# A change to a kernel

A Trainium2 kernel in raw Bass. Each change is traced through the code before it is run; then its result is given, and at the end why.

## The inputs

From the reference program:

~~~python
D_MODEL = 1024
BATCH = 1
SEQ = 512
DEPTH = 1
EPS = 1e-6
N_MOD = 6
CONV_WIDTH = D_MODEL
CONV_KERNEL = 31
MLSTM_HEADS = 4
MLSTM_HEAD_DIM = D_MODEL // MLSTM_HEADS
MLSTM_WIDTH = MLSTM_HEADS * MLSTM_HEAD_DIM
QK_CONV = 4
CHUNK = 64
D_FF = ((8 * D_MODEL + 3 * 256 - 1) // (3 * 256)) * 256
N_GLU = 2 * CONV_WIDTH
N_QK = 2 * MLSTM_WIDTH
N_V = MLSTM_WIDTH
N_O = MLSTM_WIDTH
N_IF = 2 * MLSTM_HEADS
N_MERGE = 2 * D_MODEL
N_IN = N_GLU + N_QK + N_V + N_O + N_IF + N_MERGE
IN_SPLITS = (N_GLU, N_GLU + N_QK, N_GLU + N_QK + N_V, N_GLU + N_QK + N_V + N_O,
             N_GLU + N_QK + N_V + N_O + N_IF)
F_BIAS_OFFSET = N_GLU + N_QK + N_V + N_O + MLSTM_HEADS
DEPTH_2 = 2
N_MEM = 256
HEAD_DIM = 64
MIX_WIDTH = 3 * D_MODEL // 4
MIX_HEADS = MIX_WIDTH // HEAD_DIM
MEM_HEADS = 4
MEM_WIDTH = MEM_HEADS * HEAD_DIM
NSA_KV_GROUPS = 4
NSA_GROUP_SIZE = MIX_HEADS // NSA_KV_GROUPS
KV_WIDTH = NSA_KV_GROUPS * HEAD_DIM
CMP_BLOCK = 32
CMP_STRIDE = 16
SEL_BLOCK = 64
def setup_inputs(seed=0):
    out = dict(first_inputs(seed))
    for name, value in second_inputs(seed + 1).items():
        if name != "x":
            out[name + "_2"] = value
    return out
def setup_inputs(seed=0):
    import zlib
    import numpy as np
    out = dict(_drawn_inputs(seed))
    spreads = {}
    factors = {'conv_dw_b': 8.0,
     'conv_ln_g': 3.247,
     'conv_ln_b': 8.0,
     'b_conv_pw': 8.0,
     'qk_conv_b': 8.0,
     'mlstm_norm_g': 4.103,
     'norm_mem_2': 8.0,
     'rw_w2_2': 25.33,
     'rw_k_k_2': 23.325,
     'rw_lnx_w_2': 11.818,
     'rw_lnx_b_2': 28.792,
     'nsa_gate_b_2': 4.764,
     'nsa_cmp_pos_2': 2.706,
     'rw_k_a_2': 3.319,
     'rw_r_k_2': 2.669}
    for name, (base, spread) in spreads.items():
        noise = np.random.default_rng([zlib.crc32(name.encode()), seed]).standard_normal(out[name].shape)
        drawn = base * np.exp(spread * noise) if base else spread * noise
        out[name] = __import__('jax').numpy.asarray(drawn.astype(out[name].dtype))
    for name, factor in factors.items():
        out[name] = (out[name] * factor).astype(out[name].dtype)
    return out
~~~

## The kernel

This version passes the check below. Parts that the changes do not touch are left out, as marked.

~~~python
from contextlib import ExitStack
import numpy as np
import concourse.bass as bass
from concourse import mybir
P = 128
D = 1024
S = 512
DT = D // P
SLOT_COLS = 256
# ... lines 10 to 16 stand in the diff
MT = 2
HEADS = 12
GROUPS = 4
DH = 64
N_CMP = (S - 32) // 16 + 1
CHUNK = 64
SBUF_END = 224 * 1024
EPS = 1e-6
GN_EPS = 64e-5
BIG = 1.0e30
F32 = mybir.dt.float32
F32R = mybir.dt.float32r
ACT = mybir.ActivationFunctionType
ALU = mybir.AluOpType
AX = mybir.AxisListType
PHASES_LIST = [
    ("ada1", 8, 8),
    ("glu", 8, 8),
    ("qk", 8, 8),
    ("v", 4, 4),
    ("if", 1, 1),
    ("ada2", 16, 16),
    ("pw", 4, 4),
    ("o", 4, 4),
    ("merge", 8, 8),
    ("w_out", 4, 4),
    ("up_a", 22, 22), ("down_a", 12, 4),
    ("memkv0", 2, 2), ("nsa", 11, 11), ("wo0", 4, 4), ("up_b", 22, 22), ("down_b", 12, 4),
    ("memkv1", 2, 2), ("rwkv", 12, 12), ("wo1", 4, 4), ("up_c", 22, 22), ("down_c", 12, 4),
]
def phase_table():
    table, n, u = {}, 0, 0
    for name, slots, units in PHASES_LIST:
        table[name] = (n, u)
        n += slots
        u += units
    return table, n, u
PH, N_SLOTS, N_UNITS = phase_table()
COLS_LIST = [
    ("c", 8), ("b_ada", 48), ("norm_mix_g", 8), ("b_glu", 16), ("b_qk", 16), ("b_o", 8), ("b_merge", 16),
    ("b_i", 1), ("b_f", 1), ("conv_w", 8 * TAPS), ("conv_b", 8), ("ln_g", 8), ("ln_b", 8), ("b_pw", 8),
    ("qk_w", 16 * QK_TAPS), ("qk_b", 16), ("mlstm_g", 8), ("ffn_g", 8), ("final_g", 8),
    ("norm1", 16), ("norm_mem", 16), ("norm2", 16), ("final2", 8),
    ("mu", 21), ("w0", 6), ("a0", 6), ("k_k", 6), ("k_a", 6), ("r_k", 6), ("lnx_w", 6), ("lnx_b", 6),
    ("row_gate_b", 36),
    ("ident", P), ("after", P), ("dist", S), ("dist_c", 4 * N_CMP), ("seen_c", 4 * N_CMP),
]
def cols_table():
    table, at = {}, 0
    for name, n in COLS_LIST:
        table[name] = (at, n)
        at += n
    return table, at
CT, N_COLS = cols_table()
# ... lines 71 to 87 left out
def stream_of_weights(a):
# ... lines 89 to 111 left out
    assert len(slots) == N_SLOTS
    return np.stack(slots)
def parameter_columns(a):
# ... lines 115 to 125 left out
    c["conv_w"] = a["conv_dw_w"][0].reshape(TAPS, 8, P).transpose(2, 1, 0).reshape(P, -1)
# ... lines 127 to 152 left out
    for name, n in COLS_LIST:
        assert c[name].shape == (P, n), (name, c[name].shape)
# ... lines 155 to 208 left out
class Kernel:
# ... lines 210 to 216 left out
    def on(self, name, value):
        return self.sem(name), value + SHARED.get(name, (name, 0))[1]
    def col(self, name, j=0, n=1):
        at, width = CT[name]
        return self.cols[:, at + j:at + j + n]
# ... lines 222 to 264 left out
def pool_convolution(k, pool):
    ch = Chain(pool, k.sem("pool_step"))
    pool.wait_ge(*k.on("psum_free", 4 + PH["qk"][1]))
    acc, tap = k.pool_acc[:], k.pool_tap[:]
    for t in range(CONV_POOL, DT):
        for m in range(TAPS):
            src, w = k.aT[:, t, m:m + S], k.col("conv_w", t * TAPS + m)
            if m == 0:
                if t > CONV_POOL:
                    pool.wait_ge(*k.on("conv_pool", t - CONV_POOL))
                ch.link(pool.tensor_scalar(acc, src, w, k.col("conv_b", t), ALU.mult, ALU.add))
                continue
            ch.link(pool.tensor_scalar(tap, src, w, None, ALU.mult))
            if m < TAPS - 1:
                ch.link(pool.tensor_tensor(acc, acc, tap, ALU.add))
            else:
                pool.tensor_tensor(k.aT[:, t, 0:S], acc, tap, ALU.add).then_inc(k.sem("conv_pool"), 1)
# ... lines 282 to 315 left out
def pe_linear(k, pe, phase, rhs, slots=None, first=0, width=S, natural=False,
# ... lines 317 to 320 left out
    def some(count, n, u):
        def body(i):
            for j in range(count[1]):
                pe.wait_ge(*k.on("psum_free", i * 4 + (u + j + 1)))
                pe_slot(k, pe, n, j, i, 4, rhs, width=width, banks=bank_pair(u + j), natural=natural)
        rounds(pe, count[0], body)
# ... lines 327 to 330 left out
    if slots // 4:
        some((slots // 4, 4), n0, u0)
    if slots % 4:
        some((1, slots % 4), n0 + slots // 4 * 4, u0 + slots // 4 * 4)
# ... lines 335 to 342 left out
def pe_stay_warm(k, pe, bank, count):
    for _ in range(count):
        pe.matmul(k.ps[:, bank], k.one[:], k.cols[:, 0:S], start=True, stop=True)
# ... lines 346 to 393 left out
def pe_mean(k, pe, name, src, tiles, width, bank, inv, ready):
    for t in range(tiles):
        ready(t)
        pe.matmul(k.ps[:, bank, 0:width], inv[:], src(t), start=(t == 0), stop=(t == tiles - 1)) \
            .then_inc(k.sem(name), 1)
def act_squares(k, act, name, src, tiles, width, wbuf=0):
    for t in range(tiles):
        if t >= 2:
            act.wait_ge(*k.on(name + "_sum", t - 1))
        act.activation(k.work[:, wbuf + t % 2, 0:width], src(t), ACT.Square).then_inc(k.sem(name + "_sq"), 1)
def pe_squares(k, pe, name, tiles, width, bank, inv, wbuf=0):
    pe_mean(k, pe, name + "_sum", lambda t: k.work[:, wbuf + t % 2, 0:width], tiles, width, bank, inv,
# ... lines 406 to 414 left out
def dve_scale_split(k, dve, name, src, scale, shift, low, high, tiles, width, func_after=False):
    def one(t):
        if t < tiles:
            if t >= 2:
                dve.wait_ge(*k.on(name + "_lo", t - 1))
            dve.scalar_tensor_tensor(k.work[:, 2 + t % 2, 0:width], src(t), scale(t), k.rstd[:, 0:width],
                                     ALU.mult, ALU.mult).then_inc(k.sem(name + "_t"), 1)
    one(0)
    for t in range(tiles):
        one(t + 1)
        dve.wait_ge(*k.on(name + "_hi", t + 1))
        w = k.work[:, 2 + t % 2, 0:width]
# ... lines 427 to 433 left out
def act_scale_split(k, act, name, shift, high, tiles, width, func=None):
    for t in range(tiles):
        act.wait_ge(*k.on(name + "_t", t + 1))
        w = k.work[:, 2 + t % 2, 0:width]
# ... lines 438 to 451 left out
def pcol(k, name, j):
    at, _ = CT[name]
    if isinstance(j, int):
        return k.cols[:, at + j:at + j + 1]
    return k.cols[:, bass.ds(j + at, 1)]
def ml_scores_range(i):
    return i * P, S - i * P
SC_OFF = [0, 512, 896, 1152]
EARLY_ADA = 6
ADA_AFTER = {"scores": (0, 0, 0, 0), "sums": (2, 2, 2, 2), "var": (1, 1, 0, 0)}
ADA_BANKS = (0, 3)
def pe_mlstm(k, pe):
    pe_all_taken(k, pe, "ada2")
    slots = iter(range(16))
    def modulation(count):
        for _ in range(count):
            j = next(slots)
            if j >= 2:
                pe.wait_ge(*k.on("ada_read", j - 1))
            pe_ada_slot(k, pe, PH["ada2"][0] + j, ADA_BANKS[j % 2])
    modulation(EARLY_ADA)
    pe.wait_ge(*k.on("ml_g", 1))
    for i in range(4):
        mm = pe.transpose(k.ps[:, 4, 4 * i:4 * i + 4], k.rows[0:4, 0, i * P:(i + 1) * P],
                          k.col("ident", 0, 4)[0:4, :])
    mm.then_inc(k.sem("ml_gT"), 1)
    pe.wait_ge(*k.on("ml_rows", 1))
    pe.wait_ge(*k.on("sel_landed", 16))
    pe.wait_ge(*k.on("ml_gcol", 1))
    for h in range(ML_HEADS):
        if h:
            pe.wait_ge(*k.on("ml_std", h))
            pe.wait_ge(*k.on("ml_hc", h))
        pe.wait_ge(*k.on("ada_read", EARLY_ADA + sum(sum(v[:h]) for v in ADA_AFTER.values())))
        sel = k.sel[:, h]
        pe.matmul(k.ps[:, 1], sel, k.rows[0:4, 1], start=True, stop=True)
        pe.matmul(k.ps[:, 2], sel, k.rows[0:4, 2], start=True, stop=True).then_inc(k.sem("ml_bc"), 1)
        for i in range(4):
            t0, n = ml_scores_range(i)
            if 4 * h + i >= 2:
                pe.wait_ge(*k.on("ml_sc", 4 * h + i - 1))
            for c in range(2):
                mm = pe.matmul(k.ps[:, 3 + i % 2, 0:n], k.kT[:, 2 * h + c, t0:t0 + P],
                               k.qT[:, 2 * h + c, t0:S], start=(c == 0), stop=(c == 1))
            mm.then_inc(k.sem("ml_S"), 1)
        modulation(ADA_AFTER["scores"][h])
        for i in range(4):
            t0, n = ml_scores_range(i)
            pe.wait_ge(*k.on("ml_sc", 4 * h + i + 1))
            sc = k.scT[:, SC_OFF[i]:SC_OFF[i] + n]
            for e in range(2):
                pe.matmul(k.ps[:, 5 + e, t0:S], k.v[:, i, h * 256 + e * P:h * 256 + (e + 1) * P], sc,
                          start=(i == 0), stop=(i == 3))
            mm = pe.matmul(k.ps[:, 7, t0:S], k.one[:], sc, start=(i == 0), stop=(i == 3))
        mm.then_inc(k.sem("ml_num"), 1)
        modulation(ADA_AFTER["sums"][h])
        if h == ML_HEADS - 1:
            pe.wait_ge(*k.on("conv", CONV_POOL))
            pe.wait_ge(*k.on("conv_pool", DT - CONV_POOL))
            pe_mean(k, pe, "cln_mean", lambda t: k.aT[:, t, 0:S], DT, S, 4, k.inv_d, lambda t: None)
        pe.wait_ge(*k.on("ml_h", 2 * (h + 1)))
        for e in range(2):
            mm = pe.matmul(k.ps[:, 1], k.inv_h[:], k.qT[:, 2 * h + e], start=(e == 0), stop=(e == 1))
        mm.then_inc(k.sem("ml_mean"), 1)
        for e in range(2):
            pe.wait_ge(*k.on("ml_sq", 2 * h + e + 1))
            mm = pe.matmul(k.ps[:, 2], k.inv_h[:], k.work[:, 2 + e], start=(e == 0), stop=(e == 1))
        mm.then_inc(k.sem("ml_var"), 1)
        modulation(ADA_AFTER["var"][h])
def tensor_block1(k, pe):
    pe.wait_ge(*k.on("c_silu", 1))
    pe.wait_ge(*k.on("psum_free", 4))
    for j in range(8):
        if j == 7:
            pe.wait_ge(*k.on("ada1_read", 1))
        pe_ada_slot(k, pe, j, 1 + j % 7)
        if j == 1:
            pe.wait_ge(*k.on("consts", 1))
            pe_squares(k, pe, "n1", DT, S, 0, k.inv_d)
    h = (k.h_hi, k.h_lo)
    pe_linear(k, pe, "glu", h, ready="n1_lo")
    pe_linear(k, pe, "qk", h)
    pe_linear(k, pe, "v", h, width=256, natural=True)
    pe_linear(k, pe, "if", h)
    pe_mlstm(k, pe)
    pe_all_taken(k, pe, "pw")
    pe.wait_ge(*k.on("ml_out", 2 * ML_HEADS))
    pe_squares(k, pe, "cln", DT, S, 1, k.inv_d)
    pe_linear(k, pe, "pw", (k.cs_hi, k.cs_lo), ready="cln_lo")
    pe_linear(k, pe, "o", h)
    pe_linear(k, pe, "merge", h)
    pe_linear(k, pe, "w_out", (k.cs_hi, k.cs_lo), ready="y_lo")
    pe_ffn(k, pe, "a")
def pe_ffn(k, pe, name):
    n = "nf" + name
    pe_all_taken(k, pe, "up_" + name)
    pe_squares(k, pe, n, DT, S, 0, k.inv_d)
    pe_linear(k, pe, "up_" + name, (k.h_hi, k.h_lo), ready=n + "_lo")
    pe_down(k, pe, "down_" + name, (k.hid_hi, k.hid_lo), "hid_lo_" + name)
def act_mlstm_gates(k, act):
    act.wait_ge(*k.on("ml_neg", 1))
    act.activation(k.rows[0:4, 3], k.rows[0:4, 3], ACT.Exp).then_inc(k.sem("ml_exp"), 1)
    act.wait_ge(*k.on("ml_exp", 1))
    act.activation(k.rows[0:4, 3], k.rows[0:4, 3], ACT.Ln, bias=1.0).then_inc(k.sem("ml_ln"), 1)
    act.wait_ge(*k.on("ml_fm", 1))
    act.activation(k.rows[0:4, 2], k.rows[0:4, 2], ACT.Exp).then_inc(k.sem("ml_rows"), 1)
def act_mlstm_heads(k, act):
    for h in range(ML_HEADS):
        act.wait_ge(*k.on("ml_nm", h + 1))
        for i in range(4):
            _, n = ml_scores_range(i)
            if i >= 2:
                act.wait_ge(*k.on("ml_sc", 4 * h + i - 1))
            g = k.gcol[:, 4 * i + h:4 * i + h + 1]
            act.activation(k.work[:, 2 + i % 2, 0:P], k.work[:, 1, i * P:(i + 1) * P], ACT.Exp, bias=g) \
                .then_inc(k.sem("ml_D"), 1)
            if i < 3:
                act.activation(k.work[:, 2 + i % 2, P:n], k.work[:, 0, (i + 1) * P:S], ACT.Exp, bias=g) \
                    .then_inc(k.sem("ml_D"), 1)
        for e in range(2):
            act.wait_ge(*k.on("ml_hc", 2 * h + e + 1))
            act.activation(k.work[:, 2 + e], k.qT[:, 2 * h + e], ACT.Square).then_inc(k.sem("ml_sq"), 1)
        act.wait_ge(*k.on("ml_var", h + 1))
        act.activation(k.std[:], k.ps[:, 2], ACT.Sqrt, bias=k.eps[:, 0:1]).then_inc(k.sem("ml_std"), 1)
def scalar_block1(k, act):
# ... lines 577 to 586 left out
    def glu(i, base, j, bank):
        if j % 2:
            act.wait_ge(*k.on("psum_free", i * 4 + (4 + PH["glu"][1] + j - 1)))
            for e in range(2):
                g = i * 4 + (8 + (j // 2) * 2 + e)
                act.activation(k.work[:, e], k.ps[:, bank + e], ACT.Sigmoid, bias=pcol(k, "b_glu", g)) \
                    .then_inc(k.sem("glu_sig"), 1)
    act_linear(k, act, "glu", glu)
    def qk(i, base, j, bank):
# ... lines 596 to 599 left out
        for e in range(2):
            t = slot_tile(i, base, j, e)
            act.wait_ge(*k.on("qk_conv", i * 8 + (2 * j + e + 1)))
            act.activation(pick(k.qkT, t), k.work[:, e], ACT.Silu).then_inc(k.sem("qk_done"), 1)
# ... lines 604 to 611 left out
    for t in range(DT):
# ... lines 613 to 615 left out
        act.activation(k.work[:, t % 2], k.aT[:, t, 0:S], ACT.Square).then_inc(k.sem("cln_sq"), 1)
# ... lines 617 to 619 left out
    def gate(name, phase):
        def evac(i, base, j, bank):
            for e in range(2):
                act.wait_ge(*k.on("psum_free", i * 4 + (4 + PH[phase][1] + base + j)))
                act.activation(k.work[:, e], k.ps[:, bank + e], ACT.Sigmoid,
# ... lines 625 to 638 left out
        dve.tensor_tensor(low(t), src(t), high(t).bitcast(F32), ALU.subtract).then_inc(k.sem(name + "_lo"), 1)
def act_ffn(k, act, name, shift):
    n = "nf" + name
    u0 = PH["up_" + name][1]
    act.wait_ge(*k.on("psum_free", 4 + u0))
    act_squares(k, act, n, lambda t: k.xT[:, t], DT, S)
    act_std(k, act, n, DT, S, 0)
    act_scale_split(k, act, n, shift, lambda t: k.h_hi[:, t], DT, S)
    def evac(i, base, j, bank):
        if j % 2 == 0:
            for e in range(2):
                if e == 0:
                    act.wait_ge(*k.on("psum_free", i * 4 + (4 + u0 + base + j)))
                act.activation(k.work[:, e], k.ps[:, bank + e], ACT.Silu).then_inc(k.sem("silu_" + name), 1)
        else:
            act.wait_ge(*k.on("psum_free", i * 4 + (4 + u0 + base + j + 1)))
            for e in range(2):
                t = i * 4 + (base + j - 1 + e)
                act.activation(pick(k.hid_hi, t), k.work[:, 2 + e], ACT.Copy).then_inc(k.sem("hid_hi_" + name), 1)
    act_linear(k, act, "up_" + name, evac)
    act_down(k, act, "down_" + name)
def dve_linear(k, dve, phase, evac, slots=None, first=0, chain=None, per=0):
    n0, u0 = PH[phase]
    n0, u0 = n0 + first, u0 + first
    slots = slots or dict((p, s) for p, s, _ in PHASES_LIST)[phase]
    def body(i, base, count):
        for j in range(count):
            dve.wait_ge(*k.on("mm_done", i * 8 + 2 * (n0 + base + j + 1)))
            evac(i, base, j, bank_pair(u0 + base + j))
    if slots // 4:
        if chain:
            chained_rounds(chain, slots // 4, per, lambda i: body(i, 0, 4))
        else:
            rounds(dve, slots // 4, lambda i: body(i, 0, 4))
    if slots % 4:
        body(0, slots // 4 * 4, slots % 4)
def dve_ada_slot(k, dve, ch, n, tile, bank, read, before):
    dve.wait_ge(*k.on("w_low", n + 1))
    if before:
        dve.wait_ge(*k.on(read, before))
    for e in range(2):
        c = e * P
        ins = dve.tensor_tensor_reduce(out=k.diag[:], in0=k.ps[:, bank, c:c + P], in1=k.col("ident", 0, P),
                                       scale=1.0, scalar=0.0, op0=ALU.mult, op1=ALU.add,
                                       accum_out=k.mod[:, tile + e:tile + e + 1])
        if e == 0:
# ... lines 685 to 690 stand in the diff
    def some(self, count):
        k, dve = self.k, self.dve
        for _ in range(min(count, TAPS * CONV_POOL - self.at)):
# ... lines 694 to 700 stand in the diff
                self.ch.link(dve.tensor_scalar(acc, src, w, k.col("conv_b", t), ALU.mult, ALU.add))
            elif m < TAPS - 1:
                self.ch.link(dve.scalar_tensor_tensor(acc, src, w, acc, ALU.mult, ALU.add))
            else:
                dve.scalar_tensor_tensor(k.aT[:, t, 0:S], src, w, acc, ALU.mult, ALU.add) \
                    .then_inc(k.sem("conv"), 1)
class Modulation:
    def __init__(self, k, dve, ch):
        self.k, self.dve, self.ch, self.at = k, dve, ch, 0
    def some(self, count):
        for _ in range(count):
            j = self.at
            dve_ada_slot(self.k, self.dve, self.ch, PH["ada2"][0] + j, 16 + 2 * j, ADA_BANKS[j % 2],
                         "ada_read", j)
            self.at += 1
def dve_mlstm_gates(k, dve, ch, mod):
    R = lambda j: k.rows[0:4, j]
    bank = bank_pair(PH["if"][1])
    n = PH["if"][0]
    dve.wait_ge(*k.on("mm_done", 2 * (n + 1)))
    ch.link(dve.tensor_scalar(R(0), k.ps[0:4, bank], k.col("b_i")[0:4, :], None, ALU.add))
    ch.link(dve.tensor_scalar(R(1), k.ps[0:4, bank + 1], k.col("b_f")[0:4, :], None, ALU.add))
    dve.memset(R(4), 0.0).then_inc(k.sem("psum_free"), 1)
    dve.wait_ge(*k.on("psum_free", 4 + PH["if"][1] + 1))
    dve.scalar_tensor_tensor(R(3), R(1), -1.0, R(1), ALU.mult, ALU.min).then_inc(k.sem("ml_neg"), 1)
    mod.some(2)
    dve.wait_ge(*k.on("ml_ln", 1))
    ch.link(dve.scalar_tensor_tensor(R(3), R(1), 0.0, R(3), ALU.min, ALU.subtract))
    ch.link(dve.tensor_tensor_scan(R(1), R(4), R(3), 0.0, ALU.add, ALU.add))
    dve.tensor_tensor(R(0), R(0), R(1), ALU.subtract).then_inc(k.sem("ml_g"), 1)
    dve.wait_ge(*k.on("ml_g", 1))
    ch.link(dve.tensor_tensor_scan(R(3), R(0), R(4), 0.0, ALU.max, ALU.add))
    ch.link(dve.scalar_tensor_tensor(R(2), R(1), -1.0, R(3), ALU.mult, ALU.subtract))
    dve.tensor_scalar(R(1), R(3), -1.0, None, ALU.mult).then_inc(k.sem("ml_fm"), 1)
    dve.wait_ge(*k.on("ml_fm", 1))
    mod.some(EARLY_ADA - 2)
def dve_mlstm_heads(k, dve, ch, conv, mod):
    dve.wait_ge(*k.on("ml_gT", 1))
    dve.tensor_copy(k.gcol[:], k.ps[:, 4, 0:16]).then_inc(k.sem("ml_gcol"), 1)
    for h in range(ML_HEADS):
        dve.wait_ge(*k.on("ml_bc", h + 1))
        ch.link(dve.tensor_copy(k.work[:, 0], k.ps[:, 1]))
        for i in range(4):
            ins = dve.tensor_tensor(k.work[:, 1, i * P:(i + 1) * P], k.work[:, 0, i * P:(i + 1) * P],
                                    k.col("after", 0, P), ALU.add)
            if i < 3:
                ch.link(ins)
        ins.then_inc(k.sem("ml_nm"), 1)
        nd = 0
        for i in range(4):
            t0, n = ml_scores_range(i)
            nd += 2 if i < 3 else 1
            dve.wait_ge(*k.on("ml_S", 4 * h + i + 1))
            dve.wait_ge(*k.on("ml_D", 7 * h + nd))
# ... lines 755 to 761 stand in the diff
        ch.link(dve.reciprocal(k.work[:, 1], k.work[:, 1]))
        for e in range(2):
# ... lines 764 to 774 stand in the diff
            t = 2 * h + e
# ... lines 776 to 782 stand in the diff
    ch.link(dve.memset(k.aT[:, :, 0:TAPS - 1], 0.0))
    dve.memset(k.qpre[:, :, 0:QK_TAPS - 1], 0.0).then_inc(k.sem("consts"), 1)
    dve.memset(k.mod[:], 0.0).then_inc(k.sem("psum_free"), 4)
    dve.wait_ge(*k.on("psum_free", 4))
    dve.wait_ge(*k.on("cols_landed", 16))
    dve_rstd(k, dve, "n1", S)
    for j in range(8):
        dve_ada_slot(k, dve, ch, j, 2 * j, 1 + j % 7, "ada1_read", j)
    dve.wait_ge(*k.on("ada1_read", 8))
    dve.tensor_tensor(k.mod[:, 0:16], k.mod[:, 0:16], k.col("b_ada", 0, 16), ALU.add) \
        .then_inc(k.sem("psum_free"), 8)
    dve.wait_ge(*k.on("psum_free", 4 + PH["glu"][1]))
    ch.link(dve.scalar_tensor_tensor(k.A[:], k.mod[:, 8:16], 1.0, k.col("norm_mix_g", 0, 8), ALU.add, ALU.mult))
    dve_scale_split(k, dve, "n1", lambda t: k.xT[:, t], lambda t: k.A[:, t:t + 1],
                    lambda t: k.mod[:, t:t + 1], lambda t: k.h_lo[:, t], lambda t: k.h_hi[:, t], DT, S)
    def glu(i, base, j, bank):
        if j % 2:
            for e in range(2):
                t = i * 4 + ((j // 2) * 2 + e)
                dve.wait_ge(*k.on("glu_sig", i * 4 + ((j // 2) * 2 + e + 1)))
                u = PH["glu"][1] + j - 1
                if isinstance(t, int):
                    out = k.aT[:, t, TAPS - 1:TAPS - 1 + S]
                else:
                    out = k.aT[:, bass.ds(t, 1), TAPS - 1:TAPS - 1 + S].rearrange("p a n -> p (a n)")
                ins = dve.scalar_tensor_tensor(out, k.ps[:, bank_pair(u) + e], pcol(k, "b_glu", t),
                                               k.work[:, e], ALU.add, ALU.mult)
                if e:
                    ins.then_inc(k.sem("psum_free"), 2)
    dve_linear(k, dve, "glu", glu)
    dve.wait_ge(*k.on("psum_free", 4 + PH["qk"][1]))
    conv = LongConvolution(k, dve, ch)
    def qk(i, base, j, bank):
        for e in range(2):
            t = slot_tile(i, base, j, e)
            dve.wait_ge(*k.on("qk_pre", i * 8 + (2 * j + e + 1)))
            out = k.work[:, e]
            for m in range(QK_TAPS):
                src, w = k.qpre[:, e, m:m + S], pcol(k, "qk_w", t * QK_TAPS + m)
                if m == 0:
                    ins = dve.tensor_scalar(out, src, w, pcol(k, "qk_b", t), ALU.mult, ALU.add)
                else:
                    ins = dve.scalar_tensor_tensor(out, src, w, out, ALU.mult, ALU.add)
                if m < QK_TAPS - 1:
                    ch.link(ins)
            ins.then_inc(k.sem("qk_conv"), 1)
        dve.memset(k.zero[:], 0.0).then_inc(k.sem("psum_free"), 1)
    n0, u0 = PH["qk"]
    for j in range(8):
        dve.wait_ge(*k.on("mm_done", 2 * (n0 + j + 1)))
        qk(0, 0, j, bank_pair(u0 + j))
        conv.some(8)
    dve.wait_ge(*k.on("row_bv_landed", 16))
    def v(i, base, j, bank):
        for e in range(2):
            c = (base + j) * 256
            ins = dve.tensor_tensor(k.v[:, 2 * e:2 * e + 2, c:c + 256],
                                    k.ps[:, bank + e].rearrange("p (t c) -> p t c", t=2),
                                    k.row_bv2[:, :, c:c + 256], ALU.add)
        ins.then_inc(k.sem("psum_free"), 1)
        conv.some(15)
# ... lines 844 to 850 stand in the diff
    dve.wait_ge(*k.on("ada_read", 16))
    dve.tensor_tensor(k.mod[:, 16:48], k.mod[:, 16:48], k.col("b_ada", 16, 32), ALU.add) \
        .then_inc(k.sem("psum_free"), 16)
    dve.wait_ge(*k.on("cln_mean", DT))
    for t in range(DT):
        dve.tensor_tensor(k.aT[:, t, 0:S], k.aT[:, t, 0:S], k.ps[:, 4], ALU.subtract).then_inc(k.sem("cln_c"), 1)
    dve_rstd(k, dve, "cln", S)
    dve_scale_split(k, dve, "cln", lambda t: k.aT[:, t, 0:S], lambda t: pcol(k, "ln_g", t), None,
                    lambda t: k.cs_lo[:, t], lambda t: k.cs_hi[:, t], DT, S)
    def pw(i, base, j, bank):
        for e in range(2):
            t = 2 * (base + j) + e
            ins = dve.tensor_scalar(k.aT[:, t, 0:S], k.ps[:, bank + e], pcol(k, "b_pw", t), None, ALU.add)
            if e == 0:
                ch.link(ins)
        ins.then_inc(k.sem("psum_free"), 1)
    dve_linear(k, dve, "pw", pw)
    dve.wait_ge(*k.on("psum_free", 4 + PH["o"][1]))
    dve.wait_ge(*k.on("ml_out", 2 * ML_HEADS))
    def o(i, base, j, bank):
        for e in range(2):
            t = 2 * (base + j) + e
            dve.wait_ge(*k.on("sig_o", t + 1))
            ins = dve.tensor_tensor(k.qT[:, t], k.qT[:, t], k.work[:, e], ALU.mult)
            if e == 0:
                ch.link(ins)
        ins.then_inc(k.sem("psum_free"), 1)
    dve_linear(k, dve, "o", o)
    dve.wait_ge(*k.on("psum_free", 4 + PH["merge"][1]))
    def merge(i, base, j, bank):
        for e in range(2):
            t = 2 * j + e
            dve.wait_ge(*k.on("sig_merge", 2 * (base + j) + e + 1))
            if base == 0:
                ins = dve.tensor_tensor(k.aT[:, t, 0:S], k.aT[:, t, 0:S], k.work[:, e], ALU.mult)
            else:
                ch.link(dve.tensor_tensor(k.qT[:, t], k.qT[:, t], k.work[:, e], ALU.mult))
                ins = dve.tensor_tensor(k.qT[:, t], k.qT[:, t], k.aT[:, t, 0:S], ALU.add)
            if e == 0:
                ch.link(ins)
        ins.then_inc(k.sem("psum_free"), 1)
        dve.wait_ge(*k.on("psum_free", 4 + PH["merge"][1] + base + j + 1))
    n0, u0 = PH["merge"]
    for s in range(8):
        dve.wait_ge(*k.on("mm_done", 2 * (n0 + s + 1)))
        merge(0, s // 4 * 4, s % 4, bank_pair(u0 + s))
# ... lines 897 to 915 left out
def dve_ffn(k, dve, ch, name, scale, shift, gain):
# ... lines 917 to 921 left out
    def evac(i, base, j, bank):
        if j % 2 == 0:
            return
        for e in range(2):
            dve.wait_ge(*k.on("silu_" + name, i * 4 + (base + j - 1 + e + 1)))
            ins = dve.tensor_tensor(k.work[:, 2 + e], k.work[:, e], k.ps[:, bank + e], ALU.mult)
# ... lines 928 to 931 left out
        for e in range(2):
            t = i * 4 + (base + j - 1 + e)
            dve.wait_ge(*k.on("hid_hi_" + name, i * 4 + (base + j - 1 + e + 1)))
            dve.tensor_tensor(pick(k.hid_lo, t), k.work[:, 2 + e], pick(k.hid_hi, t).bitcast(F32),
# ... lines 936 to 959 left out
def act_memory(k, act, i, before=None):
# ... lines 961 to 970 left out
def pe_memory(k, pe, i):
    s = str(i)
    pe_all_taken(k, pe, "memkv" + s)
    pe_squares(k, pe, "mem" + s, DT, N_MEM, 0, k.inv_d)
    n0, u0 = PH["memkv" + s]
    m = (k.m_hi, k.m_lo)
    pe.wait_ge(*k.on("psum_free", u0 + 1))
    pe_slot(k, pe, n0, 0, 0, 4, m, width=N_MEM, banks=bank_pair(u0), ready="mem" + s + "_lo")
    pe.wait_ge(*k.on("psum_free", u0 + 2))
    par = (n0 + 1) % 2
    pe.wait_ge(*k.on("w_low", n0 + 2))
    for e in range(2):
        for kt in range(DT):
            for a, (x, w) in enumerate(((k.m_hi, k.w_hi[par]), (k.m_hi, k.w_lo[par]), (k.m_lo, k.w_hi[par]))):
                mm = pe.matmul(k.ps[:, bank_pair(u0 + 1) + e, 0:256], x[:, kt, e * P:(e + 1) * P],
                               w[:, kt, :], start=(kt == 0 and a == 0), stop=(kt == DT - 1 and a == 2))
        mm.then_inc(k.sem("mm_done"), 1)
def dve_memory(k, dve, i):
    s = str(i)
    dve_rstd(k, dve, "mem" + s, N_MEM)
    dve_scale_split(k, dve, "mem" + s, lambda t: k.memT[:, t], lambda t: pcol(k, "norm_mem", 8 * i + t), None,
                    lambda t: k.m_lo[:, t], lambda t: k.m_hi[:, t], DT, N_MEM)
    n0, u0 = PH["memkv" + s]
    for j, dst in enumerate((k.mkT, k.mv)):
        dve.wait_ge(*k.on("mm_done", 2 * (n0 + j + 1)))
        b = bank_pair(u0 + j)
        dve.tensor_copy(dst[:], k.ps[:, b:b + 2, 0:N_MEM]).then_inc(k.sem("psum_free"), 1)
def alibi_slopes():
    eight = [2.0 ** -(i + 1) for i in range(8)]
    more = [2.0 ** (-0.5 * (i + 1)) for i in range(16)][0::2][:HEADS - 8]
    return [float(np.float32(v)) for v in eight + more]
TURN_LAG, VALUE_LAG = 2, 4
def attention_tiles(which):
    tiles, groups = [], []
    for i in range(4):
        for kind in which:
            for h0, n in ((0, 4),) if kind == "mem" else ((0, 6), (6, 6)):
                tiles += [(kind, i, h0 + h, len(groups)) for h in range(n)]
                groups.append((kind, i, h0, n, len(tiles)))
    return tiles, groups
def attention_keys(k, kind, i, h):
    half = slice((h % 2) * DH, (h % 2) * DH + DH)
    if kind == "mem":
        q = k.mq[half, h // 2, i * P:(i + 1) * P]
        return q, k.mkT[half, h // 2, :], N_MEM, [(P, k.mv[:, j, h * DH:(h + 1) * DH]) for j in range(2)]
    g = h // 3
    q = k.nq[half, h // 2, i * P:(i + 1) * P]
    if kind == "cmp":
        return q, k.kcb[half, g * N_CMP:(g + 1) * N_CMP], N_CMP, [(N_CMP, k.vcb[:, g, :])]
    keys, values = (k.kds, k.vs) if kind == "sel" else (k.kdw, k.vw)
    return q, keys[half, g, 0:(i + 1) * P], (i + 1) * P, \
        [(P, values[:, j, g * DH:(g + 1) * DH]) for j in range(i + 1)]
# ... lines 1023 to 1028 stand in the diff
            q, keys, width, _ = attention_keys(k, kind, i, h)
            if step >= 3:
                pe.wait_ge(*k.on("at_neg" + s, step - 2))
            pe.matmul(k.ps[:, step % 3, 0:width], q, keys, start=True, stop=True) \
                .then_inc(k.sem("at_scores" + s), 1)
        t = step - TURN_LAG
        if 0 <= t < n:
            kind, i, h, g = tiles[t]
            _, _, width, _ = attention_keys(k, kind, i, h)
            pe.wait_ge(*k.on("at_exp" + s, t + 1))
            if kind == "cmp":
                pe.wait_ge(*k.on("at_seen" + s, sum(x[0] == "cmp" for x in tiles[:t + 1])))
            if t >= 2:
                pe.wait_ge(*k.on("at_pT" + s, t - 1))
            for j in range(-(-width // P)):
                w = min(P, width - j * P)
                mm = pe.transpose(k.ps[0:w, 3 + t % 2, j * P:(j + 1) * P], k.ap[:, t % 4, j * P:j * P + w],
                                  k.col("ident", 0, P))
            mm.then_inc(k.sem("at_turned" + s), 1)
        t = step - VALUE_LAG
        if t >= 0:
            kind, i, h, g = tiles[t]
            _, _, width, values = attention_keys(k, kind, i, h)
            c = (h - groups[g][2]) * DH
            if c == 0 and g >= 3:
                pe.wait_ge(*k.on("at_group" + s, g - 2))
            pe.wait_ge(*k.on("at_pT" + s, t + 1))
            for j, (rows, v) in enumerate(values):
                mm = pe.matmul(k.ps[:, 5 + g % 3, c:c + DH], k.apT[0:rows, t % 3, j * P:(j + 1) * P], v,
                               start=(j == 0), stop=(j == len(values) - 1))
            mm.then_inc(k.sem("at_out" + s), 1)
def act_attention(k, act, which, s):
    tiles, groups = attention_tiles(which)
    for t, (kind, i, h, g) in enumerate(tiles):
        _, _, width, _ = attention_keys(k, kind, i, h)
        c = h - groups[g][2]
        act.wait_ge(*k.on("at_neg" + s, t + 1))
        if c == 0 and g >= 3:
            act.wait_ge(*k.on("at_group" + s, g - 2))
        p = k.ap[:, t % 4, 0:width]
        act.activation(p, p, ACT.Exp, scale=-1.0, bias=k.amax[:, t % 4:t % 4 + 1],
                       accum_out=k.asum[:, g % 3, c:c + 1]).then_inc(k.sem("at_exp" + s), 1)
def dve_attention(k, dve, ch, which, s):
    tiles, groups = attention_tiles(which)
    n = len(tiles)
    for step in range(n + VALUE_LAG + 1):
        t = step - TURN_LAG
# ... lines 1076 to 1109 left out
def dve_combine(k, dve, ch, s, g, group):
# ... lines 1111 to 1120 left out
    at = (768 if kind == "mem" else h0 * DH) - k.cat_from
    dst = k.cat[:, i, at:at + n * DH]
    if kind in ("mem", "cmp"):
        ins = dve.tensor_tensor(dst.rearrange("p (h d) -> p h d", d=DH), src, wb, ALU.mult)
    else:
        tmp = k.work[:, 0, 0:n * DH]
# ... lines 1127 to 1162 left out
def act_norm_stats(k, act, name, after=None):
# ... lines 1164 to 1191 left out
def tensor_layer0(k, pe):
    pe_all_taken(k, pe, "memkv0")
    pe_squares(k, pe, "fin1", DT, S, 0, k.inv_d)
# ... lines 1195 to 1197 left out
    pe_squares(k, pe, "l0", DT, S, 0, k.inv_d)
# ... lines 1199 to 1303 left out
def rw_orders():
# ... lines 1305 to 1310 left out
    for s in range(SETS):
        for p in range(2):
            pe += [(n, s, p) for n in ("U", "A", "TV", "SS", "BON", "TB", "TK", "AA", "AC", "BC")]
            act += [(n, s, p) for n in ("sgw", "a", "kk2", "W", "Wi", "Wp", "std", "natB", "natK")]
            dve += [(n, s, p) for n in ("kk0", "L", "kp", "rk", "at", "hats", "rt", "natV", "bv", "D", "O", "DT",
# ... lines 1316 to 1340 left out
class Steps:
# ... lines 1342 to 1346 left out
    def done(self, ins, name):
        assert self.ORDERS[self.engine][self.n] == name, (self.engine, self.n, name)
        self.n += 1
        ins.then_inc(self.sem, 1)
    def after(self, engine, name):
        self.eng.wait_ge(self.k.sem("rw_" + engine), self.NUMBER[engine][name])
def chunks(ap):
    return ap.rearrange("p (c n) -> p c n", n=CHUNK)
def pe_small(k, pe, bank, lhs, rhs, transpose=False):
    for c in range(CH):
        for half in HALVES:
            cs = slice(c * CHUNK, (c + 1) * CHUNK)
            out = k.ps[half, bank, cs]
            mm = pe.matmul(out, lhs[half, cs], k.i64[half, :] if transpose else rhs[half, cs],
                           start=True, stop=True)
    return mm
def pe_twofold(k, pe, bank, lhs, rhs):
    for c in range(CH):
        for half in HALVES:
            out = k.ps[half, bank + c // 4, c % 4 * 2 * CHUNK:(c % 4 + 1) * 2 * CHUNK]
            mm = pe.matmul(out.rearrange("p (x n) -> p x n", x=2), lhs[half, c * CHUNK:(c + 1) * CHUNK],
                           rhs(half, c), start=True, stop=True)
    return mm
def twofold(k, bank, x):
    return k.ps[:, bank:bank + 2].rearrange("p b (c x n) -> p (b c) x n", x=2, n=CHUNK)[:, :, x]
def apart(tensor, half, first, second):
    d = second - first
    return tensor[half, first:first + 2 * d].rearrange("p (x m) -> p x m", x=2)[:, :, 0:CHUNK]
def tensor_layer1(k, pe):
    st = Steps(k, "pe", pe)
    pe_memory(k, pe, 1)
    pe_all_taken(k, pe, "rwkv")
    pe_squares(k, pe, "l1", DT, S, 0, k.inv_d)
    pe_linear(k, pe, "rwkv", (k.h_hi, k.h_lo), ready="l1_lo")
    pe_all_taken(k, pe, "wo1")
    pe.wait_ge(*k.on("rw_params", 16 * 4))
    st.after("act", "sig_g")
    for s in range(SETS):
        for p in range(2):
            j = 2 * s + p
            js = slice(j * P, (j + 1) * P)
            if s or p:
                st.after("dve", ("CV", s, 0) if p else ("out", s - 1, 1))
                st.after("act", ("natK", s, 0) if p else ("ystd", s - 1, 1))
            st.done(pe.matmul(k.ps[:, 0], k.wa2[HALVES[0], js], k.zwa[HALVES[0]], start=True, stop=True), ("U", s, p))
            st.done(pe.matmul(k.ps[:, 1], k.wa2[HALVES[1], js], k.zwa[HALVES[1]], start=True, stop=True), ("A", s, p))
            st.done(pe_small(k, pe, 6, k.v3[:, j], None, transpose=True), ("TV", s, p))
            st.after("act", ("kk2", s, p))
# ... lines 1395 to 1400 stand in the diff
            st.done(pe_small(k, pe, 7, k.at[:, p], k.t2), ("AA", s, p))
            def at_rt(half, c):
                return apart(k.wide, half, k.at_in_wide + p * S + c * CHUNK, k.r3_in_wide + j * S + c * CHUNK)
            st.after("act", ("std", s, p))
            st.after("dve", ("rt", s, p))
            st.done(pe_twofold(k, pe, 0, k.t2, at_rt), ("AC", s, p))
            st.after("dve", ("bv", s, p))
            st.done(pe_twofold(k, pe, 2, k.t4, at_rt), ("BC", s, p))
        for p in range(2):
            b = 4 * p
            st.after("dve", ("CV", s, 1))
            st.after("act", ("natK", s, 1))
            st.done(pe_small(k, pe, b, k.DT_[p], k.D_[p]), ("D2", s, p))
            st.done(pe_small(k, pe, b + 1, k.D_[p], k.DT_[p]), ("D2T", s, p))
        for p in range(2):
            b = 4 * p
            st.after("dve", ("D2", s, p))
            st.after("act", ("D2T", s, p))
            st.done(pe_small(k, pe, b, k.D2T_[p], k.D2_[p]), ("D4", s, p))
            st.done(pe_twofold(k, pe, b + 1, k.D2_[p], lambda half, c: k.DX[p][half, :, c * CHUNK:(c + 1) * CHUNK]),
                    ("D4T", s, p))
        for p in range(2):
            b = 4 * p
            st.after("dve", ("X1", s, p))
            st.after("act", ("D4T", s, p))
            st.done(pe_small(k, pe, b, k.DT_[p], k.D_[p]), ("D8", s, p))
            st.done(pe_small(k, pe, b + 1, k.D_[p], k.XT_[p]), ("X2", s, p))
        for p in range(2):
            st.after("dve", ("X2", s, p))
            st.done(pe_small(k, pe, 4 * p + 2, k.D2_[p], k.XT_[p]), ("X3", s, p))
        for p in range(2):
            b = 4 * p
            st.after("dve", ("X3", s, p))
            st.done(pe_small(k, pe, b, k.O_[p], k.XT_[p]), ("ZT", s, p))
            st.done(pe_twofold(k, pe, b + 1, k.XT_[p], lambda half, c: apart(
                k.mats, half, k.i64_in_mats, k.O_in_mats[p] + c * CHUNK)), ("X", s, p))
        for p in range(2):
            st.after("dve", ("ZT", s, p))
            st.after("act", ("Z", s, p))
            st.done(pe_small(k, pe, 4 * p + 3, k.DT_[p], k.D_[p]), ("Z2", s, p))
        for p in range(2):
            st.after("act", ("Z2", s, p))
            st.after("dve", ("IZ", s, p))
            st.done(pe_small(k, pe, 4 * p, k.D2T_[p], k.E_[p]), ("U2", s, p))
        for p in range(2):
            st.after("dve", ("U2", s, p))
# ... lines 1447 to 1449 left out
        for c in range(CH):
# ... lines 1451 to 1454 left out
            for p in range(2):
                for half in HALVES:
                    out = k.ps[half, 0, p * DH:(p + 1) * DH]
                    pe.matmul(out, k.at[half, p, cs], k.M[half, m, p], start=True, stop=False)
# ... lines 1459 to 1499 left out
    pe_squares(k, pe, "fin2", DT, S, 0, k.inv_d)
# ... lines 1501 to 1575 left out
def vector_layer1(k, dve, ch):
# ... lines 1577 to 1586 left out
    for t in range(21):
        st.after("act", ("z", t))
        z = k.zbuf[:, t % 2]
        ch.link(dve.tensor_tensor(k.work[:, t % 2], z[:, 0:S], z[:, 1:1 + S], ALU.subtract))
        st.done(dve.scalar_tensor_tensor(dsts[t], k.work[:, t % 2], pcol(k, "mu", t), z[:, 1:1 + S],
# ... lines 1592 to 1647 left out
def vector_pair(k, dve, ch, st, s, p):
# ... lines 1649 to 1669 left out
    st.done(dve.scalar_tensor_tensor(k.at[:, p], k.t2, -1.0, k.t0, ALU.mult, ALU.mult), ("at", s, p))
    st.after("dve", ("at", s, p))
# ... lines 1672 to 1727 left out
def layer1_map(k, region, h_at, rest_at):
    r = region(h_at)
    r.at[0] += 4 * 2 * S
# ... lines 1731 to 1734 left out
    k.at = k.wide[:, 0:2 * S].rearrange("p (a n) -> p a n", a=2)
# ... lines 1736 to 1740 left out
    r.at[0] += 4 * 6 * S
# ... lines 1742 to 1750 left out
    temps_at = r.at[0] + 4 * n_const
# ... lines 1752 to 1764 left out
    k.t0, k.t1, k.t2, k.t3 = (k.work[:, i] for i in range(4))
    k.tb = k.std[:]
    k.D2_ = [t[0], t[1]]
    k.DX = [tmp[:, 2:4], k.work[:, 0:2]]
# ... lines 1769 to 1781 left out
def build(nc, slots, cols, x, row_bv, sel, mem, pos, w1, w2, wa2, g2, rconst, out):
    with ExitStack() as ctx:
# ... lines 1784 to 1797 left out
        k.work = sb("work", [P, 4, S])
        k.std = k.rstd = sb("std", [P, S])
        k.inv_d, k.inv_h, k.one = sb("inv_d", [P, P]), sb("inv_h", [P, P]), sb("one", [P, P])
# ... lines 1801 to 1805 left out
        def region(base):
            at = [base]
            def place(name, shape, dt=F32):
                size = 4 * int(np.prod(shape[1:]))
                t = nc.alloc_sbuf_tensor_at(name, shape, dt, offset=at[0])
                at[0] += -(-size // 32) * 32
                return t
            place.at = at
# ... lines 1814 to 1817 left out
        k.aT = r("aT", [P, DT, TAPS - 1 + S])
        k.qkT = r("qkT", [P, 2 * DT, S])
        k.qT, k.kT = k.qkT[:, 0:DT], k.qkT[:, DT:2 * DT]
        cs_at = r.at[0] - DT * S * 4
# ... lines 1822 to 1824 left out
        k.sel = r("sel", [4, ML_HEADS, P])
        early_at = r.at[0]
# ... lines 1827 to 1831 left out
        assert r.at[0] <= SBUF_END
        r = region(early_at)
        k.scT, k.conv_late = r("scT", [P, 1280]), r("conv_late", [P, S])
# ... lines 1835 to 1847 left out
        stage_at = r.at[0]
# ... lines 1849 to 1866 left out
        assert r.at[0] <= rest_at
# ... lines 1868 to 1926 left out
~~~

## The check

Each version is built for the chip and then run in the instruction-level simulator with its race detector on. The run must end, and the outputs must be finite and agree with the reference within bounds. A version can fail by a data race, a semaphore race, a deadlock, NaN or inf, wrong values, a read of memory that it has not written, or a refusal by the build. The simulator fills memory that was never written with NaN and refuses most reads of bytes that still belong to an earlier tile. The race detector takes semaphore waits and drains, with what follows from them, as order. Queue order serves between TensorE's matmuls and transposes, except in the row-tile case below; on another engine it does not order a compute instruction's write after an earlier compute instruction's read, whatever the distance. It also counts as data races, when nothing orders them, two engines on one PSUM bank and 32-partition quadrant, reads included; two matmuls from different row tiles of one tiling mode into one bank and quadrant; and two Pool instructions in which different Q7 cores both read or both write the same 16 partitions, the cores being counted from each operand's start partition. A wait on an engine's compute instruction covers its earlier compute instructions. Most reads of SBUF or PSUM bytes last written under another tensor's name are refused, padding included.

## Change 1, to the kernel above

~~~diff
--- before.py
+++ after.py
@@ -10,7 +10,7 @@
 FF = 2816
 FT = FF // P
 TAPS = 31
-CONV_POOL = 5
+CONV_POOL = 7
 QK_TAPS = 4
 ML_HEADS = 4
 N_MEM = 256
@@ -685,6 +685,7 @@
             ch.link(ins)
         else:
             ins.then_inc(k.sem(read), 1)
+CONV_EARLY = 4
 class LongConvolution:
     def __init__(self, k, dve, ch):
         self.k, self.dve, self.ch, self.at = k, dve, ch, 0
@@ -694,7 +695,7 @@
             t, m = divmod(self.at, TAPS)
             self.at += 1
             src, w = k.aT[:, t, m:m + S], k.col("conv_w", t * TAPS + m)
-            acc = k.work[:, 2] if t < CONV_POOL - 1 else k.conv_late[:]
+            acc = k.work[:, 2] if t < CONV_EARLY else k.conv_late[:]
             if m == 0:
                 if t:
                     dve.wait_ge(*k.on("conv", t))
@@ -755,7 +756,7 @@
             dve.scalar_tensor_tensor(k.scT[:, SC_OFF[i]:SC_OFF[i] + n], k.ps[:, 3 + i % 2, 0:n], 1.0 / 16,
                                      k.work[:, 2 + i % 2, 0:n], ALU.mult, ALU.mult).then_inc(k.sem("ml_sc"), 1)
         ch.link(dve.tensor_copy(k.work[:, 0], k.ps[:, 2]))
-        conv.some(6)
+        conv.some(9)
         dve.wait_ge(*k.on("ml_num", h + 1))
         ch.link(dve.tensor_tensor(k.work[:, 0], k.ps[:, 7], k.work[:, 0], ALU.max))
         ch.link(dve.scalar_tensor_tensor(k.work[:, 1], k.ps[:, 7], -1.0, k.work[:, 0], ALU.mult, ALU.max))
@@ -764,11 +765,13 @@
             dve.tensor_tensor(k.qT[:, 2 * h + e], k.ps[:, 5 + e], k.work[:, 1], ALU.mult) \
                 .then_inc(k.sem("ml_h"), 1)
         mod.some(ADA_AFTER["sums"][h])
+        conv.some(3)
         dve.wait_ge(*k.on("ml_mean", h + 1))
         for e in range(2):
             dve.wait_ge(*k.on("ml_h", 2 * h + e + 1))
             dve.tensor_tensor(k.qT[:, 2 * h + e], k.qT[:, 2 * h + e], k.ps[:, 1], ALU.subtract) \
                 .then_inc(k.sem("ml_hc"), 1)
+        conv.some(6)
         dve.wait_ge(*k.on("ml_std", h + 1))
         ch.link(dve.reciprocal(k.rstd[:], k.std[:]))
         for e in range(2):
@@ -776,7 +779,7 @@
             dve.scalar_tensor_tensor(k.qT[:, t], k.qT[:, t], pcol(k, "mlstm_g", t), k.rstd[:],
                                      ALU.mult, ALU.mult).then_inc(k.sem("ml_out"), 1)
         mod.some(ADA_AFTER["var"][h])
-        conv.some(5)
+        conv.some(6)
 def vector_block1(k, dve, ch):
     for ap, value in ((k.inv_d, 1.0 / D), (k.inv_h, 1.0 / 256), (k.one, 1.0), (k.eps, EPS)):
         ch.link(dve.memset(ap[:], value))
@@ -844,7 +847,7 @@
     dve_linear(k, dve, "v", v)
     mod = Modulation(k, dve, ch)
     dve_mlstm_gates(k, dve, ch, mod)
-    assert conv.at == TAPS * (CONV_POOL - 1)
+    assert conv.at == TAPS * CONV_EARLY
     dve_mlstm_heads(k, dve, ch, conv, mod)
     assert conv.at == TAPS * CONV_POOL
     assert mod.at == 16
@@ -1023,6 +1026,7 @@
 def pe_attention(k, pe, which, s):
     tiles, groups = attention_tiles(which)
     n = len(tiles)
+    pe_stay_warm(k, pe, 7, 8)
     for step in range(n + VALUE_LAG):
         if step < n:
             kind, i, h, g = tiles[step]
@@ -1395,6 +1399,7 @@
             st.done(pe.matmul(k.ps[:, 2], k.blk1[:], k.t3, start=True, stop=True), ("SS", s, p))
             st.after("dve", ("rk", s, p))
             st.done(pe.matmul(k.ps[:, 3], k.blk1[:], k.tb, start=True, stop=True), ("BON", s, p))
+            pe_stay_warm(k, pe, 7, 7)
             st.after("dve", ("hats", s, p))
             st.done(pe_small(k, pe, 4, k.t2, None, transpose=True), ("TB", s, p))
             st.done(pe_small(k, pe, 5, k.t4, None, transpose=True), ("TK", s, p))
~~~

### Trace

1. The hunks, in order.
 - `CONV_POOL = 5` becomes 7. This moves the tile split of the long convolution and sets the bounds of `range(CONV_POOL, DT)`, the waits on `conv` and `conv_pool`, and the clamp in `LongConvolution.some`.
 - `CONV_EARLY = 4` is a new module constant.
 - The accumulator choice becomes `t < CONV_EARLY` (`k.work[:, 2]` or `k.conv_late`).
 - In `dve_mlstm_heads`: `conv.some(6)` becomes 9, a `conv.some(3)` is added before the `ml_mean` wait, a `conv.some(6)` is added before the `ml_std` wait, and the last `conv.some(5)` becomes 6.
 - The assert after the gates becomes `conv.at == TAPS * CONV_EARLY`.
 - `pe_attention` gains `pe_stay_warm(k, pe, 7, 8)`: eight matmuls into bank 7.
 - `tensor_layer1` gains `pe_stay_warm(k, pe, 7, 7)` after `BON`: seven matmuls into bank 7.

2. The Pool side. `for t in range(CONV_POOL, DT)` is now range(7, 8), so only t=7 runs. The branch `if t > CONV_POOL` is never taken. m=0 writes `acc`, m=1..29 multiply and add, and m=30 writes `k.aT[:, 7, 0:S]` with one increment of `conv_pool`. PE waits for `DT - CONV_POOL` = 1. The counts agree, and Pool reads tile 7 only, while the Vector engine has tiles 0 to 6, so the two engines share no tile of `aT`.

3. Tap counts on the Vector engine and the two asserts. The qk loop gives 8 × `conv.some(8)` = 64, and the v loop 4 × `conv.some(15)` = 60. The sum is 124 = 31 × 4, so the assert on `TAPS * CONV_EARLY` holds. Each head offers 9 + 3 + 6 + 6 = 24, and four heads 96. The remaining work is 217 − 124 = 93, and `min(count, TAPS * CONV_POOL - self.at)` clips the surplus of 3. The assert `conv.at == TAPS * CONV_POOL` holds at build, since it only counts issued taps.

4. The accumulators. Is `k.work[:, 2]` in use by the heads while a convolution tile is in it? The heads use `k.work[:, 2 + i % 2, 0:n]` from ACT and `k.work[:, 2 + e]` for squares. Tiles 0..3 end at tap 124, before `dve_mlstm_heads`, and tiles 4, 5, 6 all take `k.conv_late`. The old condition `t < CONV_POOL - 1` was also t < 4, so `CONV_EARLY` holds the split in place. Between tiles, m=0 of t=5 waits `conv` ≥ 5 and of t=6 waits `conv` ≥ 6, so the last read of `conv_late` is complete before the next overwrite. That closes the reuse of the accumulator.

5. The sources of tiles 5 and 6. Pool used to read them; now the Vector engine does. They are written by the glu step into `k.aT[..., TAPS - 1:TAPS - 1 + S]` on the Vector engine, with the left 30 columns zeroed by `memset(k.aT[:, :, 0:TAPS - 1], 0.0)`. `dve.wait_ge(*k.on("psum_free", 4 + PH["qk"][1]))` precedes the convolution and covers the glu writes. The bytes are written and ordered.

6. Timing of the completions against the waits. When does `conv` reach 7, and who needs it? Counted at each head:
 - Entering h=0: 124. Leaving it: 148.
 - h=1: 148 to 172. Tile 4 ends at tap 155, so `conv` is 5 there.
 - h=2: 172 to 196. Tile 5 ends at tap 186, so `conv` is 6.
 - h=3: enters at 196. `conv.some(9)` before the `ml_num` wait reaches 205. `conv.some(3)` before the `ml_mean` wait reaches 208.
 
 Tap 208 is 6 × 31 + 22, so tile 6 has taps 0..21 issued and 9 remain. The increment that takes `conv` to 7 belongs to m=30 of tile 6, tap 217. It is issued by the `conv.some(6)` after the `ml_hc` loop (to 214) and then the last `conv.some(6)` (3 taps, to 217).

7. PE at h=3. After the sums it issues
 `if h == ML_HEADS - 1: pe.wait_ge(*k.on("conv", CONV_POOL))`, which means 7, and only afterwards come `conv_pool`, the `cln_mean` matmuls, `pe.wait_ge(*k.on("ml_h", 8))` and the matmuls whose last one does `mm.then_inc(k.sem("ml_mean"), 1)`. So the fourth increment of `ml_mean` lies behind `conv` ≥ 7 in PE's stream.

8. The Vector engine at h=3. After `conv.some(3)` stands `dve.wait_ge(*k.on("ml_mean", h + 1))`, a wait for 4. The nine missing taps stand after this wait. `conv` is at 6 and cannot move until `ml_mean` is 4; `ml_mean` is at 3 and cannot move until `conv` is 7. Could another instruction raise either? The increments of `conv` printed are those of the m=30 tap in `LongConvolution.some`; the increment of `ml_mean` printed is the one in `pe_mlstm`. The `SHARED` offset in `on` belongs to a left-out line; it exists to keep a wait on a shared counter at the intended point and gives no ground for an early release. The Trainium skill's architecture page says that each engine has its own instruction stream and synchronises through semaphores, so a wait holds what stands behind it. This is a cycle of two waits.

9. Was this point safe before? With `CONV_POOL = 5` the heads gave 6 + 5 = 11 per head, and the needed 31 taps were complete during h=2 (33 offered). At h=3 PE's wait for `conv` ≥ 5 was already met, so the same order of waits carried no cycle. The new counts place the end of tile 6 past the `ml_mean` wait of the last head.

10. Does something stop the run before this? Modulation slots: `EARLY_ADA` and `ADA_AFTER` give 6 + 3 + 3 + 2 + 2 = 16. At h=3 PE issues slots 14 and 15 in `modulation(2)`, with waits on `ada_read` 13 and 14, which the Vector engine's earlier slots supply; it issues its own `mod.some(2)` before `conv.some(3)`. So both engines reach the cycle. The new taps at h=0..2 write `aT` and `conv_late` only, which ACT does not use in `act_mlstm_heads`; the chained steps carry `ch.link`, and the extra `conv.some(3)` and `conv.some(6)` lie between steps that wait on named counters. ACT ends up held too, at `ml_hc` 7.

11. The warm-up matmuls. In `pe_attention`, bank 7 takes eight matmuls of `k.one` by `k.cols[:, 0:S]`, both written long before. Bank 7 is next written by the group with g % 3 = 2 with `start=True`, on the same engine. In `tensor_layer1` bank 7 next takes `AA`, also with `start=True`. Earlier readers of bank 7 in the attention case lie partly in left-out lines. Both places come after block 1 and so are not executed once step 8 is met.

12. Weighing. The operands are legal, and both asserts hold, so no refusal is expected from the convolution change. The warm-up hunks leave a small open question about earlier readers of bank 7, but they come later. The cycle in step 8 is met on every schedule: PE holds at `conv` ≥ 7 with 6 reached, the Vector engine holds at `ml_mean` ≥ 4 with 3 reached. The forecast is a deadlock in the last head of the mLSTM.

Verdict before the run: it deadlocks (chance of passing: 3 in 100).

### Result

The version deadlocked.

~~~text
DeadlockException: Deadlock detected!
simulate(): machine quiescent with 14 timeline(s) still parked — deadlock:
  Core 0: PE waits for DVE, DVE waits for PE.
  The program has branches, so an instruction said to be still to come may never run.
  Core 0: PE is stuck at I-8317 (EventSemaphore, just before kernel.py:397): conv (Sem170) is 6 and must be >= 7. DVE I-3484 (TensorScalarPtr, kernel.py:706) would add 1, but comes 15 instructions after I-3459, where DVE is stuck.
  Core 0: DVE is stuck at I-3459 (EventSemaphore
~~~

## Trying a fix

Step 8 found this cycle: PE stands at `conv` 6 of 7, and DVE I-3484 lies behind I-3459, where the message is cut. A repair can supply nine more taps before the last `ml_mean` wait. Raising `conv.some(3)` to 6 supplies twelve over four heads.

~~~diff
--- before.py
+++ after.py
@@ -766,5 +766,5 @@
                 .then_inc(k.sem("ml_h"), 1)
         mod.some(ADA_AFTER["sums"][h])
-        conv.some(3)
+        conv.some(6)
         dve.wait_ge(*k.on("ml_mean", h + 1))
         for e in range(2):
~~~

Each head now offers 27 taps, so the last head enters at 205, reaches 214 before `ml_num` and 217 before `ml_mean`. `conv` then reaches 7 without PE's help, and both asserts hold. No buffer is added. The remaining risk lies in what the deadlock hid: the warm-up matmuls in bank 7, whose earlier readers partly stand in left-out lines, and offsets in `SHARED`. These look more likely sound than not. Chance of passing: 82 in 100.

The patched version passed the check.

The run confirms that three more taps per head before the `ml_mean` wait end the deadlock, and that both asserts hold; the patched version was not run on a chip. The patch cures the fault and keeps all of the change. In the last head it moves nine taps forward, so none is left for the `conv.some(6)` before the `ml_std` wait or for the one at the end of the head. Raising `conv.some(9)` to 12 gives the same count at that wait. The warm-up hunks were not tested alone; the forecast guessed at `SHARED` and left-out readers of bank 7.

## Why change 1 failed

The deciding rule comes from the code's semaphores and the Trainium skill's architecture page: each engine runs its own instruction stream and meets the others only through semaphores. Before the change, 11 taps a head completed the Vector engine's last convolution tile in the third head, so PE's wait in the fourth was already met. A chip would hang too (not run), since the skill's hang page lists unsatisfiable waits as a cause.

The trace in hindsight. The forecast was right. Steps 6 to 8 decided it, and they hold. Recounted: 217 − 124 = 93 against 96 offered, 208 − 186 = 22 taps of tile 6. The message is cut before it names the counter that DVE waits for; that it is `ml_mean` follows from the code, and the patch bears it out. Step 8's remark on `SHARED` rests on a left-out line. Step 11 left earlier readers of bank 7 open; the patched version keeps both warm-up calls, so the checker accepts them, which settles nothing about a chip.

To carry over. When work on one engine is spread over more iterations, recount at each wait how much is issued before it, and check that no engine it waits for needs the remainder first. A total that satisfies an assert at the end of the loop says nothing about that.
